# Transposed-activation refresh before each MLP: layer-norm offset staged in SBUF, with new hand-offs between the tensor, scalar and vector engines

A Trainium2 kernel in raw Bass, reviewed for correctness before it was run.

## The reference

~~~python
import math
import jax, jax.numpy as jnp
from jax import lax
import numpy as np
D_MODEL = 2048
BATCH = 1
SEQ = 256
DEPTH = 2
N_MIXERS = 2
SSD_EXPAND = 2
D_INNER = SSD_EXPAND * D_MODEL
HEAD_DIM = 64
N_HEADS = D_INNER // HEAD_DIM
N_GROUPS = 8
HEADS_PER_GROUP = N_HEADS // N_GROUPS
D_STATE = 128
CONV_WIDTH = 5
CHUNK = 128
D_BC = N_GROUPS * D_STATE
D_XBC = D_INNER + 2 * D_BC
D_IN_PROJ = D_INNER + D_XBC + 2 * N_HEADS
DT_MIN = 1e-3
DT_MAX = 1e-1
A_INIT_MIN = 1.0
A_INIT_MAX = 16.0
POOL_WINDOWS = (2, 4, 8, 16)
N_POOL_GROUPS = len(POOL_WINDOWS)
POOL_GROUP_DIM = D_MODEL // N_POOL_GROUPS
D_FF = 4 * D_MODEL
DEEPNORM_ALPHA = (2.0 * DEPTH) ** 0.25
DEEPNORM_BETA = (8.0 * DEPTH) ** -0.25
LN_EPS = 1e-5
RMS_EPS = 1e-5
N_SSD_LAYERS = (DEPTH + 1) // 2
N_POOL_LAYERS = DEPTH // 2
kernel_name = "bidir_ssd_pool_hybrid_deepnorm"
def layer_norm(x, g, b):
    xf = x.astype(jnp.float32)
    mu = jnp.mean(xf, axis=-1, keepdims=True)
    var = jnp.mean(jnp.square(xf - mu), axis=-1, keepdims=True)
    y = (xf - mu) * lax.rsqrt(var + LN_EPS) * g.astype(jnp.float32) + b.astype(jnp.float32)
    return y.astype(x.dtype)
def centred_depthwise_conv(x, w, bias):
    c = x.shape[-1]
    pad = CONV_WIDTH // 2
    y = lax.conv_general_dilated(
        x, w, window_strides=(1,), padding=[(pad, pad)],
        dimension_numbers=("NWC", "WIO", "NWC"), feature_group_count=c)
    return y + bias
def ssd_chunked(x, dt, A, Bm, Cm):
    b, T, g, r, p = x.shape
    n = Bm.shape[-1]
    c = T // CHUNK
    f32 = jnp.float32
    xdt = (x.astype(f32) * dt[..., None]).reshape(b, c, CHUNK, g, r, p)
    a_cs = jnp.cumsum((dt * A).reshape(b, c, CHUNK, g, r), axis=2)
    Bc = Bm.astype(f32).reshape(b, c, CHUNK, g, n)
    Cc = Cm.astype(f32).reshape(b, c, CHUNK, g, n)
    mask = jnp.tril(jnp.ones((CHUNK, CHUNK), dtype=bool))[None, None, :, :, None, None]
    seg = a_cs[:, :, :, None] - a_cs[:, :, None, :]
    decay = jnp.exp(jnp.where(mask, seg, -jnp.inf))
    scores = jnp.einsum("bclgn,bcsgn->bclsg", Cc, Bc)
    y_diag = jnp.einsum("bclsg,bclsgr,bcsgrp->bclgrp", scores, decay, xdt)
    decay_to_end = jnp.exp(a_cs[:, :, -1:] - a_cs)
    states = jnp.einsum("bclgn,bclgr,bclgrp->bcgrpn", Bc, decay_to_end, xdt)
    chunk_decay = jnp.exp(a_cs[:, :, -1])
    def step(h, inp):
        s_c, d_c = inp
        return h * d_c[..., None, None] + s_c, h
    h0 = jnp.zeros((b, g, r, p, n), f32)
    _, prev = lax.scan(step, h0, (jnp.moveaxis(states, 1, 0), jnp.moveaxis(chunk_decay, 1, 0)))
    prev = jnp.moveaxis(prev, 0, 1)
    y_off = jnp.einsum("bclgn,bcgrpn,bclgr->bclgrp", Cc, prev, jnp.exp(a_cs))
    return (y_diag + y_off).reshape(b, T, g, r, p)
def ssd_mixer(u, in_proj, conv_w, conv_b, dt_bias, a_log, d_skip, norm_w, out_proj):
    b, T, _ = u.shape
    f32 = jnp.float32
    zxbcdt = u @ in_proj
    z = zxbcdt[..., :D_INNER]
    xbc = zxbcdt[..., D_INNER:D_INNER + D_XBC]
    dt_raw = zxbcdt[..., D_INNER + D_XBC:]
    xbc = jax.nn.silu(centred_depthwise_conv(xbc, conv_w, conv_b))
    xs = xbc[..., :D_INNER].reshape(b, T, N_GROUPS, HEADS_PER_GROUP, HEAD_DIM)
    Bm = xbc[..., D_INNER:D_INNER + D_BC].reshape(b, T, N_GROUPS, D_STATE)
    Cm = xbc[..., D_INNER + D_BC:].reshape(b, T, N_GROUPS, D_STATE)
    dt = jax.nn.softplus(dt_raw.astype(f32).reshape(b, T, 2, N_GROUPS, HEADS_PER_GROUP)
                         + dt_bias.astype(f32).reshape(2, N_GROUPS, HEADS_PER_GROUP))
    A = -jnp.exp(a_log.astype(f32)).reshape(2, N_GROUPS, HEADS_PER_GROUP)
    flip = lambda t: jnp.flip(t, axis=1)
    y_fwd = ssd_chunked(xs, dt[:, :, 0], A[0], Bm, Cm)
    y_bwd = flip(ssd_chunked(flip(xs), flip(dt[:, :, 1]), A[1], flip(Bm), flip(Cm)))
    y = y_fwd + y_bwd + xs.astype(f32) * d_skip.astype(f32).reshape(N_GROUPS, HEADS_PER_GROUP)[..., None]
    gy = (y.reshape(b, T, D_INNER) * jax.nn.silu(z.astype(f32))).reshape(b, T, N_GROUPS, D_INNER // N_GROUPS)
    gy = gy * lax.rsqrt(jnp.mean(jnp.square(gy), axis=-1, keepdims=True) + RMS_EPS)
    gy = gy.reshape(b, T, D_INNER) * norm_w.astype(f32)
    return gy.astype(u.dtype) @ out_proj
def pool_mixer(u, w, bias, scale):
    b, T, _ = u.shape
    uf = u.astype(jnp.float32)
    cs = jnp.concatenate([jnp.zeros((b, 1, D_MODEL), jnp.float32), jnp.cumsum(uf, axis=1)], axis=1)
    t = jnp.arange(T)
    groups = []
    for gi, win in enumerate(POOL_WINDOWS):
        lo_c, hi_c = gi * POOL_GROUP_DIM, (gi + 1) * POOL_GROUP_DIM
        start = t - win // 2
        lo = jnp.clip(start, 0, T)
        hi = jnp.clip(start + win, 0, T)
        csg = cs[..., lo_c:hi_c]
        wsum = jnp.take(csg, hi, axis=1) - jnp.take(csg, lo, axis=1)
        cnt = (hi - lo).astype(jnp.float32)[None, :, None]
        groups.append(wsum / cnt - uf[..., lo_c:hi_c])
    m = jnp.stack(groups, axis=2).astype(u.dtype)
    y = jnp.einsum("btgc,gcd->btgd", m, w) + bias
    return y.reshape(b, T, D_MODEL) * scale
def sq_relu_mlp(u, w1, w2):
    return jnp.square(jax.nn.relu(u @ w1)) @ w2
def setup_inputs(seed: int = 0) -> dict:
    key = jax.random.key(seed)
    ks = jax.random.split(key, 20)
    f32 = jnp.float32
    nrm = lambda k, shape: jax.random.normal(k, shape, f32)
    x = nrm(ks[0], (BATCH, SEQ, D_MODEL))
    ssd_in_proj = nrm(ks[1], (N_SSD_LAYERS, D_MODEL, D_IN_PROJ)) * D_MODEL ** -0.5
    ssd_conv_w = nrm(ks[2], (N_SSD_LAYERS, CONV_WIDTH, 1, D_XBC)) * CONV_WIDTH ** -0.5
    ssd_conv_b = 0.01 * nrm(ks[3], (N_SSD_LAYERS, D_XBC))
    u_dt = jax.random.uniform(ks[4], (N_SSD_LAYERS, 2, N_HEADS), f32)
    dt0 = jnp.exp(u_dt * (math.log(DT_MAX) - math.log(DT_MIN)) + math.log(DT_MIN))
    dt0 = jnp.maximum(dt0, 1e-4)
    ssd_dt_bias = dt0 + jnp.log(-jnp.expm1(-dt0))
    ssd_A_log = jnp.log(jax.random.uniform(ks[5], (N_SSD_LAYERS, 2, N_HEADS), f32, A_INIT_MIN, A_INIT_MAX))
    ssd_D = 1.0 + 0.1 * nrm(ks[6], (N_SSD_LAYERS, N_HEADS))
    ssd_norm_w = 1.0 + 0.1 * nrm(ks[7], (N_SSD_LAYERS, D_INNER))
    ssd_out_proj = nrm(ks[8], (N_SSD_LAYERS, D_INNER, D_MODEL)) * (D_INNER ** -0.5 * DEEPNORM_BETA)
    pool_w = nrm(ks[9], (N_POOL_LAYERS, N_POOL_GROUPS, POOL_GROUP_DIM, POOL_GROUP_DIM)) * (POOL_GROUP_DIM ** -0.5 * DEEPNORM_BETA)
    pool_b = 0.01 * nrm(ks[10], (N_POOL_LAYERS, N_POOL_GROUPS, POOL_GROUP_DIM))
    pool_scale = 1.0 + 0.1 * nrm(ks[11], (N_POOL_LAYERS, D_MODEL))
    mlp_w1 = nrm(ks[12], (DEPTH, D_MODEL, D_FF)) * D_MODEL ** -0.5
    mlp_w2 = nrm(ks[13], (DEPTH, D_FF, D_MODEL)) * (D_FF ** -0.5 * DEEPNORM_BETA)
    ln_mix_g = 1.0 + 0.1 * nrm(ks[14], (DEPTH, D_MODEL))
    ln_mix_b = 0.01 * nrm(ks[15], (DEPTH, D_MODEL))
    ln_ffn_g = 1.0 + 0.1 * nrm(ks[16], (DEPTH, D_MODEL))
    ln_ffn_b = 0.01 * nrm(ks[17], (DEPTH, D_MODEL))
    return {"x": x, "ssd_in_proj": ssd_in_proj, "ssd_conv_w": ssd_conv_w, "ssd_conv_b": ssd_conv_b,
            "ssd_dt_bias": ssd_dt_bias, "ssd_A_log": ssd_A_log, "ssd_D": ssd_D, "ssd_norm_w": ssd_norm_w,
            "ssd_out_proj": ssd_out_proj, "pool_w": pool_w, "pool_b": pool_b, "pool_scale": pool_scale,
            "mlp_w1": mlp_w1, "mlp_w2": mlp_w2, "ln_mix_g": ln_mix_g, "ln_mix_b": ln_mix_b,
            "ln_ffn_g": ln_ffn_g, "ln_ffn_b": ln_ffn_b}
def reference(x, ssd_in_proj, ssd_conv_w, ssd_conv_b, ssd_dt_bias, ssd_A_log, ssd_D, ssd_norm_w,
              ssd_out_proj, pool_w, pool_b, pool_scale, mlp_w1, mlp_w2, ln_mix_g, ln_mix_b,
              ln_ffn_g, ln_ffn_b):
    for i in range(DEPTH):
        j = i // N_MIXERS
        if i % N_MIXERS == 0:
            mix = ssd_mixer(x, ssd_in_proj[j], ssd_conv_w[j], ssd_conv_b[j], ssd_dt_bias[j],
                            ssd_A_log[j], ssd_D[j], ssd_norm_w[j], ssd_out_proj[j])
        else:
            mix = pool_mixer(x, pool_w[j], pool_b[j], pool_scale[j])
        x = layer_norm(DEEPNORM_ALPHA * x + mix, ln_mix_g[i], ln_mix_b[i])
        x = layer_norm(DEEPNORM_ALPHA * x + sq_relu_mlp(x, mlp_w1[i], mlp_w2[i]), ln_ffn_g[i], ln_ffn_b[i])
    return x
_drawn_inputs = setup_inputs
def setup_inputs(seed=0):
    import zlib
    import numpy as np
    out = dict(_drawn_inputs(seed))
    spreads = {}
    factors = {'ssd_conv_b': 8.0, 'ssd_D': 2.688, 'pool_b': 8.0, 'ln_mix_b': 3.93, 'ln_ffn_b': 4.138}
    for name, (base, spread) in spreads.items():
        noise = np.random.default_rng([zlib.crc32(name.encode()), seed]).standard_normal(out[name].shape)
        drawn = base * np.exp(spread * noise) if base else spread * noise
        out[name] = __import__('jax').numpy.asarray(drawn.astype(out[name].dtype))
    for name, factor in factors.items():
        out[name] = (out[name] * factor).astype(out[name].dtype)
    return out
~~~

## The kernel before

This version passed the check below.

Parts that the change does not touch are left out, as marked.

~~~python
from contextlib import ExitStack
import concourse.bass as bass
from concourse import mybir
F32 = mybir.dt.float32
F32R = mybir.dt.float32r
ALU = mybir.AluOpType
ACT = mybir.ActivationFunctionType
P = 128
DM = 2048
T = 256
TT = T // P
DEPTH = 2
DI = 2 * DM
HD = 64
NH = DI // HD
NG = 8
HPG = NH // NG
TAPS = 5
PAD = TAPS // 2
DFF = 4 * DM
NB = 512
KT = DM // P
CT = NB // P
XS0, B0, DT0 = DI, 2 * DI, 2 * DI + 2 * NG * P
CH_B = DI // P
CK = 8
CHUNKS = DFF // (CK * P)
WINDOWS = (2, 4, 8, 16)
ALPHA = (2.0 * DEPTH) ** 0.25
EPS = 1e-5
TINY = 1e-30
MASKED = -1e30
RING = 8
RAW = 4
SUBK = 2
# ... lines 36 to 51 left out
class Bank:
    def __init__(self, tiles, free, full, need, filled, emptied):
        self.tiles, self.free, self.full = tiles, free, full
        self.need, self.filled, self.emptied = need, filled, emptied
def wait(eng, sem, pos):
    if pos.loop is None and pos.base <= 0:
        return
    eng.wait_ge(sem, pos.n)
Q_B0, S_B0 = 2, 0
Q_DT, S_DT = Q_B0 + 1, S_B0 + 8
Q_BC, S_BC = Q_DT + 1, S_DT + 2
Q_P0, S_P0 = Q_BC + 3, S_BC + 24
Q_P1, S_P1 = Q_P0 + 2, S_P0 + 16
Q_SSD, S_SSD = Q_P1 + 2, S_P1 + 16
Q_D3, S_D3 = Q_SSD + 3 * 8, S_SSD + 3 * 48
Q_M0, S_M0 = Q_D3 + 8, S_D3 + 16
Q_POOL, S_POOL = Q_M0 + 4 + 2 * (CHUNKS - 1), S_M0 + 32 * CHUNKS
Q_M1, S_M1 = Q_POOL + 4, S_POOL + 8
LAST_SSD = {0: 4, 2: 5, 3: 6, 4: 7}
TURN_BACK = 2
NORMED = [[0, 4, 4, 8, 12], [0, 4, 4, 8, 11]]
LN_BASE = [[0, 10, 20, 30], [0, 11, 21, 32]]
def build(nc, a, out):
    with ExitStack() as ctx:
        def sb(name, shape, dt=F32):
            return ctx.enter_context(nc.sbuf_tensor(name, shape, dt))
        def pb(name, shape):
            return ctx.enter_context(nc.psum_tensor(name, shape, F32))
        def sem(name):
            return ctx.enter_context(nc.semaphore(name))
# ... lines 82 to 91 left out
        lnb = sb("lnb", [P, 2, KT])
        warm = sb("warm", [P, 1])
        area_a = sb("area_a", [P, 2 * NG * T])
        bcT = area_a[:].rearrange("p (m g t) -> p m g t", m=2, g=NG)
        gb = area_a[:].rearrange("p (m n) -> p m n", m=2)
        area_b = sb("area_b", [P, 4 * TT * NB])
        quarter = [area_b[:, i * TT * NB:(i + 1) * TT * NB] for i in range(4)]
        pj = quarter[0].rearrange("p (t n) -> p t n", t=TT)
        xw = pj
        xs = quarter[1].rearrange("p (t n) -> p t n", t=TT)
        zs = quarter[2].rearrange("p (t n) -> p t n", t=TT)
        gy = quarter[3].rearrange("p (t n) -> p t n", t=TT)
        cv = quarter[3].rearrange("p (j n) -> p j n", j=CT)
        psc = area_b[:].rearrange("p (m n) -> p m n", m=2)
        area_c = sb("area_c", [P, 3 * 4 * P])
        offw = area_c[:, 2 * NB:3 * NB]
        hr = area_c[:, 0:TT * NB].rearrange("p (t n) -> p t n", t=TT)
        hr_up = area_c[:, 0:TT * NB].rearrange("p (m n) -> p m n", m=CT)
        ptmp = area_c[:, 2 * NB:3 * NB]
        dtw = area_c[:].rearrange("p (k t) -> p k t", k=6)
        area_d = sb("area_d", [P, 8 * P + CT * (T + 2 * PAD)])
        spare = [sb(f"spare{i}", [P, 8 * P]) for i in range(2)]
        low = spare[0][:].rearrange("p (m n) -> p m n", m=CT)
        unit = [a_.rearrange("p (d h l) -> p d h l", d=2, h=4)
                for a_ in (area_d[:, 0:8 * P], spare[0][:], area_c[:, 0:8 * P], spare[1][:])]
        cvin = area_d[:, 8 * P:8 * P + CT * (T + 2 * PAD)].rearrange("p (j n) -> p j n", j=CT)
        bands = area_d[:, 0:4 * TT * T].rearrange("p (w s t) -> p w s t", w=4, s=TT)
        cur = sb("cur", [P, 2, T])
        scores = sb("scores", [P, TT, TT, P])
        cols = sb("cols", [P, 4, P])
        dtv = cols[:, 0:2, :].rearrange("p k t -> p (k t)")
        convw = sb("convw", [P, (DI + 2 * NG * P) // P, TAPS])
        convb = sb("convb", [P, (DI + 2 * NG * P) // P])
        normw = sb("normw", [P, DI // P])
        dskip = sb("dskip", [P, NH])
        dtp = sb("dtp", [P, 4])
        ss = sb("ss", [P, TT, 3])
        bst = sb("bst", [P, TT, 4, 6])
        mv = sb("mv", [P, TT, 5])
        acc = [[pb(f"acc{i}{t}", [P, NB]) for t in range(TT)] for i in range(2)]
        tb = [pb(f"tb{i}", [P, NB]) for i in range(2)]
        sbk = [pb(f"sbk{i}", [P, NB]) for i in range(2)]
        alt = [tb, sbk]
        mix = tb + sbk
        up_banks = [acc[0] + acc[1], tb + sbk]
        fscr = nc.dram_tensor("f_scratch", (P, T), F32).ap()
        raw_in = [sem(f"raw_in{r}") for r in range(RAW)]
        hi_ready, lo_ready, w_used = sem("hi_ready"), sem("lo_ready"), sem("w_used")
        acc_full = [sem(f"acc_full{i}") for i in range(2)]
        acc_free = [[sem(f"acc_free{i}{t}") for t in range(TT)] for i in range(2)]
        xt_in = [sem(f"xt_in_part{c}") for c in range(4)]
        xt_hi, xt_lo, x_in = sem("xt_hi"), sem("xt_lo"), sem("x_in")
        ident_in, const_in, eps_set = sem("ident_in"), sem("const_in"), sem("eps_set")
        scores_set = sem("scores_set")
        tr_done, tr_hi, tr_lo = sem("tr_done"), sem("tr_hi"), sem("tr_lo")
        up_full, up_low, up_free, up_sq, up_hi, up_lo = (
            sem(n) for n in ("up_full", "up_low", "up_free", "up_sq", "up_hi", "up_lo"))
        alt_full = [sem(f"alt_full{i}") for i in range(2)]
        alt_free = [[sem(f"alt_free{i}{t}") for t in range(TT)] for i in range(2)]
        x_scaled, squared = sem("x_scaled"), sem("squared")
        h_tr = [sem(f"h_tr{t}") for t in range(TT)]
        h_hi = [sem(f"h_hi{t}") for t in range(TT)]
        h_lo = [sem(f"h_lo{t}") for t in range(TT)]
        ln_vec = [sem(f"ln_vec{t}") for t in range(TT)]
        ln_root = [sem(f"ln_root{t}") for t in range(TT)]
        ln_act = [sem(f"ln_act{t}") for t in range(TT)]
        x_norm = [sem(f"x_norm{t}") for t in range(TT)]
        q3_gain, x_norm_q3, t0_gain_q3 = sem("q3_gain"), sem("x_norm_q3"), sem("t0_gain_q3")
        gb_in = sem("gb_in")
        stored = sem("stored")
        dt_vec, dt_act = sem("dt_vec"), sem("dt_act")
        f_ready, f_saved, col_tr, col_done = (sem(n) for n in ("f_ready", "f_saved", "col_tr", "col_done"))
        cv_tr, cvin_full, pad_set, tap_done, cv_silu = (
            sem(n) for n in ("cv_tr", "cvin_full", "pad_set", "tap_done", "cv_silu"))
        cur_half = sem("cur_half")
        back_tr, xs_out, cur_done, sc_done, sc_out = (
            sem(n) for n in ("back_tr", "xs_out", "cur_done", "sc_done", "sc_out"))
        mask_in = [sem(f"mask_unit{u}_in") for u in range(4)]
        f_in = [sem(f"f_unit{u}_in") for u in range(4)]
        e_exp, m_part, m_done, yd_done = (sem(n) for n in ("e_exp", "m_part", "m_done", "yd_done"))
        xw_done, gy_skip, off_done, off_scaled = (
            sem(n) for n in ("xw_done", "gy_skip", "off_done", "off_scaled"))
# ... lines 174 to 198 left out
        def add_f(eng, g, u):
            t, hh = u // 2, u % 2
            for d in range(2):
                src = f_rows[d, bass.ds(g.times(HPG).n + 4 * hh, 4), t * P:(t + 1) * P]
                eng.dma_start(unit[u][:, d], src.partition_broadcast(P), accum_op=ALU.add).then_inc(f_in[u], 16)
        def narrow(sub):
            return sub.rearrange("p k (m n) -> p (k m) n", n=P)
        @block.sync
        def _(sp):
            def load(s, src, dst=None):
                wait(sp, lo_ready, s + (1 - RAW))
                r = s.slot(RAW)
                sp.dma_start(raw[:, r] if dst is None else dst(raw[:, r]), src).then_inc(raw_in[r], 16)
# ... lines 212 to 266 left out
        def _(pe):
            def rows(t):
                return slice(t * P, (t + 1) * P)
            def products(lhs, kts, t, q, s, first, last):
                bk = bank(q)
                if first:
                    wait(pe, bk.free[t], bk.need)
                dst = bk.tiles[t][:]
                for i, kt in enumerate(kts):
                    slot = (s + i // SUBK).slot(RING)
                    if t == 0 and i % SUBK == 0:
                        wait(pe, lo_ready, s + (i // SUBK + 1))
                    hi, lo = whi[:, slot, i % SUBK, :], wlo[:, slot, i % SUBK, :]
                    end = last and i == len(kts) - 1
                    pe.matmul(dst, lhs[1][:, kt, rows(t)], hi, start=first and i == 0, stop=False)
                    pe.matmul(dst, lhs[0][:, kt, rows(t)], hi, start=False, stop=False)
                    mm = pe.matmul(dst, lhs[0][:, kt, rows(t)], lo, start=False, stop=end)
                    if t == 1 and i % SUBK == SUBK - 1:
                        mm.then_inc(w_used, 1)
                    elif end:
                        mm.then_inc(bk.full, 1)
            def none(k):
                pass
            def wide(q, s, after=none, amid={}):
                for b in range(2):
                    for t in range(TT):
                        if 2 * b + t in amid:
                            n, inner = amid[2 * b + t]
                            products(xT, range(8 * b, 8 * b + n), t, q, s + 4 * b, b == 0, False)
                            inner()
                            products(xT, range(8 * b + n, 8 * b + 8), t, q, s + (4 * b + n // SUBK), False, b == 1)
                        else:
                            products(xT, range(8 * b, 8 * b + 8), t, q, s + 4 * b, b == 0, b == 1)
                        after(2 * b + t)
            def down(q, s, after=none, kts=range(CK), n=0):
                for t in range(TT):
                    products(hT, kts, t, q, s, True, True)
                    after(2 * n + t)
            def turn_x(first, t, ready, quarters=range(4)):
                for i in quarters:
                    u = first + 4 * t + i
                    ready(t, i)
                    wait(pe, tr_lo, Pos(u - 1))
                    for k in range(CT):
                        mm = pe.transpose(tb[u % 2][:, k * P:(k + 1) * P],
                                          x[:, t, (CT * i + k) * P:(CT * i + k + 1) * P], ident[:])
                    mm.then_inc(tr_done, 1)
            def by_tiles(lhs, groups, amid=None):
                for t in range(TT):
                    for j, (q, s, kts) in enumerate(groups):
                        if t == 1 and j == len(groups) - 1 and amid is not None:
                            n = len(kts) // 2 if len(kts) > 4 else 0
                            if n:
                                products(lhs, kts[:n], t, q, s, True, False)
                            amid()
                            products(lhs, kts[n:], t, q, s + n // SUBK, n == 0, True)
                        else:
                            products(lhs, kts, t, q, s, True, True)
            def wide_renewed(q, s, first, ready):
                turn_x(first, 0, ready, (2, 3))
                products(xT, range(0, 8), 0, q, s, True, False)
                pe.wait_ge(tr_lo, first + 3)
                products(xT, range(8, 12), 0, q, s + 4, False, False)
                turn_x(first, 1, ready, (0, 1))
                products(xT, range(12, 16), 0, q, s + 6, False, True)
                turn_x(first, 1, ready, (2, 3))
                products(xT, range(0, 8), 1, q, s, True, False)
                pe.wait_ge(tr_lo, first + 8)
                products(xT, range(8, 16), 1, q, s + 4, False, True)
            def warm_up(n):
                pe.wait_ge(scores_set, 1)
                for _ in range(n):
                    pe.matmul(sbk[0][:], scores[:, 0, 0, :], scores[:].rearrange("p t m n -> p (t m n)"), start=True, stop=True)
# ... lines 340 to 369 left out
            def score(g):
                pe.wait_ge(cur_done, (g + 1).n)
                wait(pe, gy_lo, g.times(4))
                for t in range(TT):
                    mm = pe.matmul(sbk[1][:, t * T:(t + 1) * T], cur[:, 0, rows(t)], cur[:, 1, :], start=True, stop=True)
# ... lines 375 to 382 left out
            def diag(g, u):
# ... lines 384 to 391 left out
                mm.then_inc(yd_done, 1)
            def off(g, t):
                if t == 0:
                    pe.wait_ge(sc_out, (g + 1).n)
# ... lines 396 to 479 left out
            def up(u, s):
                for i in range(KT // SUBK):
                    slot = (s + i).slot(RING)
                    wait(pe, lo_ready, s + (i + 1))
                    for m in range(CT):
                        for j in range(SUBK):
# ... lines 486 to 539 left out
            def pool_x(g):
# ... lines 541 to 546 left out
                for u in (2 * g, 2 * g + 1):
                    pe.wait_ge(tr_lo, 8 + u - 3)
                    for k in range(2):
                        ch = 2 * u + k
# ... lines 551 to 566 left out
            for g, (q, s, kts) in enumerate(pool_groups):
                if g < 3:
                    pool_x(g + 1)
                pe.wait_ge(tr_lo, 8 + 2 * g + 2)
                products(xT, kts, 0, q, s, True, True)
            for q, s, kts in pool_groups[:3]:
# ... lines 573 to 575 left out
            products(xT, kts, 1, q, s, True, True)
            mlp(Q_M1, S_M1, 1, 2, 16)
        @block.scalar
        def _(act):
            def split_hi(s):
                r = s.slot(RAW)
                act.wait_ge(raw_in[r], Pos(16 * (s.base // RAW + 1), 16 * s.step // RAW, s.loop).n)
                wait(act, w_used, s + (1 - RING))
                act.copy(whi[:, s.slot(RING)], raw[:, r]).then_inc(hi_ready, 1)
            def none(k):
                pass
            def blocks(s, n, subs, after=none, done=0):
                for b in range(n):
                    for i in range(subs):
                        if subs * b + i >= done:
                            split_hi(s + (subs * b + 4 + i))
                    for t in range(TT):
                        after(2 * b + t)
            def full(q, t, s_end):
                if t == 0:
                    act.wait_ge(acc_full[q.slot(2)], q.half().n)
                else:
                    act.wait_ge(w_used, s_end.n)
            def out_of_psum(q, t, s_end, dst, func, width=NB):
                full(q, t, s_end)
                act.activation(dst, acc[q.slot(2)][t][:, 0:width], func).then_inc(acc_free[q.slot(2)][t], 1)
            def hi_x(first, t, quarters=range(4)):
                for i in quarters:
                    u = first + 4 * t + i
                    act.wait_ge(tr_done, u + 1)
                    for k in range(CT):
                        kt = CT * i + k
                        hi = act.activation(xT[0][:, kt, t * P:(t + 1) * P], tb[u % 2][:, k * P:(k + 1) * P],
                                            ACT.Identity, bias=lnb[:, first // 16, kt:kt + 1])
                    hi.then_inc(tr_hi, 1)
            def pj_evac(q, s_end, t):
                out_of_psum(q, t, s_end, pj[:, t, :], ACT.Copy)
            def cvin_fill(k):
                act.wait_ge(cv_tr, (k + 1).n)
                for t in range(TT):
                    act.copy(cvin[:, :, PAD + t * P:PAD + (t + 1) * P],
                             tb[t][:].rearrange("p (j n) -> p j n", j=CT)).then_inc(cvin_full, 1)
            def silu_cv(k, dst):
                act.wait_ge(tap_done, (k + 1).times(TAPS * CT).n)
                act.activation(dst, cv[:], ACT.Silu).then_inc(cv_silu, 1)
            def decay(g, u):
                t, hh = u // 2, u % 2
                act.wait_ge(f_in[u], (g + 1).times(32).n)
                for d in range(2):
                    for h in range(4):
                        ex = act.activation(unit[u][:, d, h, :], unit[u][:, d, h, :], ACT.Exp,
                                            bias=cols[:, t, bass.ds(g.times(HPG).n + d * NH + 4 * hh + h, 1)])
                    ex.then_inc(e_exp, 1)
            def next_masks(g, units):
                if g.loop is None and g.base == NG - 1:
                    return
                for u in units:
                    act.wait_ge(yd_done, (g.times(4) + (u + 1)).n)
                    load_mask(act, u)
            def gy_high(g):
                act.wait_ge(gy_tr, (g + 1).n)
                for k in range(CT):
                    w = normw[:, bass.ds(g.times(CT).n + k, 1)]
                    act.activation(hT[0][:, CT * g.slot(2) + k, :], sbk[k // 2][:, (k % 2) * T:(k % 2 + 1) * T],
                                   ACT.Copy, scale=w).then_inc(gy_hi, 1)
            def chain(g, k, zq=None, z_end=None):
                if k == 0:
                    cvin_fill(g + 4)
                elif k == 1:
                    silu_cv(g + 4, cv[:])
                    act.wait_ge(sc_done, (g + 1).n)
                    wait(act, off_done, g.times(2))
                    wait(act, m_done, g.times(4))
                    act.copy(scores[:].rearrange("p t j n -> p (t j n)"), sbk[1][:]).then_inc(sc_out, 1)
                    decay(g, 0)
                elif k == 2:
                    decay(g, 1)
                    act.wait_ge(back_tr, (g + 1).n)
                    wait(act, yd_done, g.times(4))
                    wait(act, xw_done, g.times(2))
                    wait(act, gy_skip, g.times(2))
                    for t in range(TT):
                        act.copy(xs[:, t, :], tb[t][:]).then_inc(xs_out, 1)
                elif k == 3:
                    wait(act, gated, g.times(2))
                    wait(act, sumsq, g.times(2))
                    out_of_psum(zq, 0, z_end, zs[:, 0, :], ACT.Copy)
                    split_hi(z_end + 4)
# ... lines 664 to 686 left out
            def xs_group(q, s, g, prior=None, prior_z=None, done=0):
                def after(k):
                    if k == 2:
                        wait(act, off_done, g.times(2) + -1)
                        pj_evac(q, s + 8, 0)
                    if k == 3:
# ... lines 693 to 696 left out
                    if k == 3:
                        wait(act, off_done, g.times(2))
                        pj_evac(q, s + 8, 1)
                        split_hi(s + 14)
# ... lines 701 to 710 left out
            def dt_steps(k):
                if k == 0:
# ... lines 713 to 722 left out
                    act.activation(dtw[0:h, 4, 0:P], f[0:h, 0:P], ACT.Exp, scale=-1.0,
                                   bias=f[0:h, P - 1:P]).then_inc(dt_act, 1)
                    act.activation(dtw[h:P, 4, 0:P], f[h:P, P:T], ACT.Exp, scale=-1.0,
                                   bias=f[h:P, P:P + 1]).then_inc(dt_act, 1)
                    act.activation(dtw[0:h, 4, P:T], f[0:h, P:T], ACT.Exp).then_inc(dt_act, 1)
                    act.activation(dtw[h:P, 4, P:T], f[h:P, 0:P], ACT.Exp).then_inc(dt_act, 1)
                elif k == 2:
                    act.wait_ge(col_tr, 1)
                    act.copy(cols[:], tb[0][:].rearrange("p (k n) -> p k n", k=4)).then_inc(col_done, 1)
            def scale_x(t):
                act.wait_ge(x_in, 16 * TT)
                act.activation(x[:, t, :], x[:, t, :], ACT.Copy, scale=ALPHA).then_inc(x_scaled, 1)
            for c in range(4):
                act.wait_ge(xt_in[c], 16)
                act.copy(xT[0][:, CT * c:CT * (c + 1), :], xt_raw[:, CT * c:CT * (c + 1), :]).then_inc(xt_hi, 1)
                split_hi(Pos(S_B0 + 2 * c))
                split_hi(Pos(S_B0 + 2 * c + 1))
# ... lines 740 to 792 left out
            def norm(i, t):
                act.wait_ge(ln_vec[t], LN_BASE[t][i] + 5)
                act.activation(mv[:, t, 2:3], mv[:, t, 1:2], ACT.Sqrt, bias=eps[:]).then_inc(ln_root[t], 1)
                act.wait_ge(ln_vec[t], LN_BASE[t][i] + 7)
                for j in range(4):
# ... lines 798 to 800 left out
            def quick_norm(i):
                act.wait_ge(ln_vec[1], LN_BASE[1][i] + 5)
                act.activation(mv[:, 1, 2:3], mv[:, 1, 1:2], ACT.Sqrt, bias=eps[:]).then_inc(ln_root[1], 1)
                act.wait_ge(ln_vec[1], LN_BASE[1][i] + 8)
                act.activation(x[:, 1, 3 * NB:], x[:, 1, 3 * NB:], ACT.Identity, bias=mv[:, 1, 4:5],
# ... lines 806 to 824 left out
            def hi_h(u, t):
                act.wait_ge(h_tr[t], (u + 1).n)
                kt = CT * u.slot(2)
                act.copy(hT[0][:, kt:kt + CT, t * P:(t + 1) * P],
                         tb[t][:].rearrange("p (k n) -> p k n", k=CT)).then_inc(h_hi[t], 1)
            def first_chunk(q, s, u):
                hidden(q, s + 8, u, 0)
# ... lines 832 to 845 left out
            def low_up(u, s_end):
                for m in range(CT):
                    if m < CT - 1:
                        act.wait_ge(up_full, (u.times(CT - 1) + (m + 1)).n)
                    else:
                        act.wait_ge(w_used, s_end.n)
                    act.copy(low[:, m, :], up_banks[u.slot(2)][m][:, T:2 * T]).then_inc(up_low, 1)
            def hi_up(u):
                for h in range(2):
                    kt = CT * u.slot(2) + 2 * h
                    act.wait_ge(up_sq, (u.times(2) + (h + 1)).n)
                    act.copy(hT[0][:, kt:kt + 2, :], hr_up[:, 2 * h:2 * h + 2, :]).then_inc(up_hi, 1)
            def mlp_chunk(s, u, last=False):
                blocks(s, 2, 4)
# ... lines 860 to 884 left out
            act.wait_ge(ln_vec[1], LN_BASE[1][1] + 5)
            act.activation(mv[:, 1, 2:3], mv[:, 1, 1:2], ACT.Sqrt, bias=eps[:]).then_inc(ln_root[1], 1)
            for j in range(4):
                cs = slice(j * NB, (j + 1) * NB)
                act.wait_ge(ln_vec[1], LN_BASE[1][1] + 7 + j)
                act.activation(x[:, 1, cs], x[:, 1, cs], ACT.Copy, scale=mv[:, 1, 3:4]).then_inc(ln_act[1], 1)
            def hi_pool(g):
                for u in (2 * g, 2 * g + 1):
                    act.wait_ge(tr_done, 8 + u + 1)
                    act.copy(xT[0][:, 2 * u:2 * u + 2, :],
                             mix[u % 4][:].rearrange("p (k n) -> p k n", k=2)).then_inc(tr_hi, 1)
            hi_pool(0)
            split_hi(Pos(S_POOL + 4))
# ... lines 898 to 902 left out
            hi_pool(3)
            renew_x(2, Pos(S_M1), 16)
            mlp(Q_M1, S_M1, 1)
            norm(3, 0)
            quick_norm(3)
        @block.vector
        def _(dve):
            def split_lo(s):
                r, slot = s.slot(RAW), s.slot(RING)
                dve.wait_ge(hi_ready, (s + 1).n)
                dve.tensor_tensor(wlo[:, slot], raw[:, r], whi[:, slot].bitcast(F32), ALU.subtract).then_inc(lo_ready, 1)
            def none(k):
                pass
            def blocks(s, n, subs, after=none, done=0):
                for b in range(n):
                    for i in range(subs):
                        if subs * b + i >= done:
                            split_lo(s + (subs * b + 4 + i))
                    for t in range(TT):
                        after(2 * b + t)
            def full(q, t, s_end):
                if t == 0:
                    dve.wait_ge(bank(q).full, bank(q).filled.n)
                else:
                    dve.wait_ge(w_used, s_end.n)
            def lo_of(dst, src, hi, done):
                dve.tensor_tensor(dst, src, hi.bitcast(F32), ALU.subtract).then_inc(done, 1)
            def lo_x(first, t, i):
                u = first + 4 * t + i
                dve.wait_ge(tr_hi, u + 1)
                for k in range(CT):
                    kt, ts = CT * i + k, slice(t * P, (t + 1) * P)
                    lo = dve.scalar_tensor_tensor(xT[1][:, kt, ts], tb[u % 2][:, k * P:(k + 1) * P],
                                                  lnb[:, first // 16, kt:kt + 1], xT[0][:, kt, ts].bitcast(F32),
                                                  ALU.add, ALU.subtract)
                lo.then_inc(tr_lo, 1)
            def add_x(q, s_end, t, n, first=None, norm=False):
                full(q, t, s_end)
                bk = bank(q)
                cs, free = slice(n * NB, (n + 1) * NB), bk.free[t]
                if first is not None:
                    dve.wait_ge(x_norm[t], NORMED[t][first] + n + 1)
                    dve.scalar_tensor_tensor(x[:, t, cs], x[:, t, cs], ALPHA, bk.tiles[t][:],
                                             ALU.mult, ALU.add).then_inc(free, 1)
                else:
                    dve.tensor_tensor(x[:, t, cs], x[:, t, cs], bk.tiles[t][:], ALU.add).then_inc(free, 1)
                if norm:
                    dve.wait_ge(free, bk.emptied.n)
                    stats(t, n)
            def stats(t, n):
                dve.bn_stats(bst[:, t, n, :], x[:, t, n * NB:(n + 1) * NB]).then_inc(ln_vec[t], 1)
            def down(q, s, n, after=none, subs=4, first=None, norm=False, done=0):
                def both(t):
                    add_x(q, s + subs, t, n, first, norm)
                    after(2 * n + t)
                blocks(s, 1, subs, both, done)
            def set_pads():
                dve.memset(cvin[:, :, 0:PAD], 0.0).then_inc(pad_set, 1)
                dve.memset(cvin[:, :, PAD + T:PAD + T + PAD], 0.0).then_inc(pad_set, 1)
            def convolve(k, ch):
                dve.wait_ge(cvin_full, (k.times(2) + 2).n)
                n = k.times(TAPS * CT)
                for tap in range(TAPS):
                    for j in range(CT):
                        w = convw[:, bass.ds(ch.n + j, 1), tap]
                        src = cvin[:, j, tap:tap + T]
                        if tap == 0:
                            dve.tensor_scalar(cv[:, j, :], src, w, convb[:, bass.ds(ch.n + j, 1)],
                                              ALU.mult, ALU.add).then_inc(tap_done, 1)
                        else:
                            dve.wait_ge(tap_done, (n + (CT * (tap - 1) + j + 1)).n)
                            dve.scalar_tensor_tensor(cv[:, j, :], src, w, cv[:, j, :],
                                                     ALU.mult, ALU.add).then_inc(tap_done, 1)
            def gy_low(g):
                for k in range(CT):
# ... lines 978 to 980 left out
                    dve.scalar_tensor_tensor(hT[1][:, kt, :], sbk[k // 2][:, (k % 2) * T:(k % 2 + 1) * T], w,
                                             hT[0][:, kt, :].bitcast(F32), ALU.mult, ALU.subtract).then_inc(gy_lo, 1)
            def weigh_scores(g, u):
                t, n = u // 2, g.times(4) + (u + 1)
                dve.wait_ge(e_exp, n.times(2).n)
                dve.tensor_tensor(unit[u][:, 0], unit[u][:, 0], unit[u][:, 1], ALU.add).then_inc(m_part, 1)
                dve.wait_ge(sc_out, (g + 1).n)
                dve.wait_ge(m_part, n.n)
                dve.tensor_tensor(unit[u][:, 0], unit[u][:, 0], scores[:, t, t, :].unsqueeze(1).to_broadcast([P, 4, P]),
                                  ALU.mult).then_inc(m_done, 1)
            def add_off(g, t):
# ... lines 992 to 997 left out
                dve.wait_ge(gy_skip, (g.times(2) + (o + 1)).n)
                dve.tensor_tensor(gy[:, o, :], gy[:, o, :], offw, ALU.add).then_inc(gy_off, 1)
            def chain(g, k):
                if k == 0:
                    wait(dve, gy_tr, g)
                    convolve(g + 4, g.times(CT))
                elif k == 4:
                    weigh_scores(g, 2)
                    dve.wait_ge(yd_done, (g.times(4) + 2).n)
                    dve.wait_ge(gy_skip, (g.times(2) + 1).n)
                    dve.tensor_tensor(gy[:, 0, :], gy[:, 0, :], sbk[0][:], ALU.add).then_inc(gy_yd, 1)
                elif k == 5:
                    weigh_scores(g, 3)
                    add_off(g, 0)
                elif k == 6:
                    dve.wait_ge(yd_done, (g.times(4) + 4).n)
                    dve.wait_ge(gy_off, (g.times(2) + 1).n)
                    dve.tensor_tensor(gy[:, 1, :], gy[:, 1, :], sbk[0][:], ALU.add).then_inc(gy_yd, 1)
                    dve.wait_ge(gy_yd, (g.times(2) + 1).n)
                    add_off(g, 1)
# ... lines 1018 to 1052 left out
            def dt_steps(k):
# ... lines 1054 to 1059 left out
                dve.wait_ge(dt_act, 1)
                dve.tensor_scalar(dtw[:, 1, :], dtw[:, 0, :], 1.0, None, ALU.add).then_inc(dt_vec, 1)
                dve.wait_ge(dt_vec, 4)
                dve.tensor_scalar(dtw[:, 4, :], dtw[:, 1, :], -1.0, TINY, ALU.add, ALU.add).then_inc(dt_vec, 1)
                dve.wait_ge(dt_vec, 5)
                dve.reciprocal(dtw[:, 4, :], dtw[:, 4, :]).then_inc(dt_vec, 1)
                dve.wait_ge(dt_vec, 6)
                dve.wait_ge(dt_act, 3)
                dve.scalar_tensor_tensor(dtw[:, 3, :], dtw[:, 3, :], TINY, dtw[:, 4, :], ALU.add, ALU.mult).then_inc(dt_vec, 1)
                dve.wait_ge(dt_vec, 7)
                dve.tensor_tensor(dtw[:, 3, :], dtw[:, 3, :], dtw[:, 0, :], ALU.mult).then_inc(dt_vec, 1)
                dve.wait_ge(dt_vec, 8)
                dve.tensor_tensor(dtw[:, 2, :], dtw[:, 2, :], dtw[:, 3, :], ALU.add).then_inc(dt_vec, 1)
                dve.tensor_scalar(dtp[:, 3:4], dtp[:, 2:3], -1.0, None, ALU.mult).then_inc(dt_vec, 1)
                dve.wait_ge(dt_vec, 10)
                dve.tensor_scalar(dtw[:, 0, :], dtw[:, 2, :], dtp[:, 3:4], None, ALU.mult).then_inc(dt_vec, 1)
                dve.wait_ge(dt_vec, 11)
                for t in range(TT):
                    for fwd in (True, False):
# ... lines 1079 to 1081 left out
                        if not fwd:
                            a_, f = a_[:, ::-1], f[:, ::-1]
                        dve.tensor_tensor_scan(f, one, a_, 0.0, ALU.mult, ALU.add).then_inc(f_ready, 1)
                dve.wait_ge(dt_act, 4)
                dve.wait_ge(f_ready, 4)
                dve.tensor_tensor(dtw[:, 1, :], dtw[:, 1, :], dtw[:, 3, :], ALU.subtract).then_inc(dt_vec, 1)
                dve.wait_ge(dt_act, 8)
                dve.tensor_tensor(dtw[0:h, 4, 0:P], dtw[0:h, 4, 0:P], dtw[0:h, 2, 0:P], ALU.mult).then_inc(dt_vec, 1)
# ... lines 1090 to 1105 left out
            def quick_norm(i):
                def centre(j):
                    cs = slice(j * NB, (j + 1) * NB)
                    dve.scalar_tensor_tensor(x[:, 1, cs], x[:, 1, cs], mv[:, 1, 0:1], gb[:, 0, cs],
                                             ALU.subtract, ALU.mult).then_inc(ln_vec[1], 1)
                mean_var(i, 1)
                dve.wait_ge(gb_in, 32 * (i + 1))
# ... lines 1113 to 1119 left out
                for j in range(3):
# ... lines 1121 to 1124 left out
                    dve.scalar_tensor_tensor(x[:, 1, cs], x[:, 1, cs], mv[:, 1, 3:4], gb[:, 1, cs],
                                             ALU.mult, ALU.add).then_inc(x_norm[1], 1)
            def quick_gain():
                def centre(j):
                    cs = slice(j * NB, (j + 1) * NB)
                    dve.scalar_tensor_tensor(x[:, 1, cs], x[:, 1, cs], mv[:, 1, 0:1], gb[:, 0, cs],
                                             ALU.subtract, ALU.mult).then_inc(ln_vec[1], 1)
                mean_var(1, 1)
                dve.wait_ge(gb_in, 32 * 2)
# ... lines 1134 to 1188 left out
            def square_up(u):
                for m in range(CT):
                    src = up_banks[u.slot(2)][m]
                    dve.wait_ge(up_low, (u.times(CT) + (m + 1)).n)
                    dve.tensor_tensor(hr_up[:, m, :], src[:, 0:T], low[:, m, :], ALU.add).then_inc(up_free, 1)
                    if m % 2 == 1:
                        h = hr_up[:, m - 1:m + 1, :]
# ... lines 1196 to 1250 left out
            dve.wait_ge(w_used, S_DT + 2)
            dve.tensor_scalar(dtv, acc[Q_DT % 2][0][:, 0:T], dtp[:, 0:1], None, ALU.add).then_inc(
                acc_free[Q_DT % 2][0], 1)
            split_lo(Pos(S_DT + 8))
# ... lines 1255 to 1301 left out
            def lo_pool(g):
                for u in (2 * g, 2 * g + 1):
                    dve.wait_ge(tr_hi, 8 + u + 1)
                    lo_of(xT[1][:, 2 * u:2 * u + 2, :], mix[u % 4][:].rearrange("p (k n) -> p k n", k=2),
                          xT[0][:, 2 * u:2 * u + 2, :], tr_lo)
# ... lines 1307 to 1314 left out
            def pooled(g, t):
                q, cs = Pos(Q_POOL + g), slice(g * NB, (g + 1) * NB)
                full(q, t, Pos(S_POOL + 2 * g + 2))
                wait(dve, pool_added, Pos(4 * t + g))
                dve.tensor_tensor(ptmp, acc[q.slot(2)][t][:], psc[:, 0, cs], ALU.mult).then_inc(
                    acc_free[q.slot(2)][t], 1)
                dve.wait_ge(pool_bias, 2 * g + t + 1)
                dve.wait_ge(acc_free[q.slot(2)][t], (q.half() + 1).n)
                dve.scalar_tensor_tensor(x[:, t, cs], x[:, t, cs], ALPHA, ptmp, ALU.mult, ALU.add).then_inc(pool_added, 1)
                dve.wait_ge(pool_added, 4 * t + g + 1)
                stats(t, g)
# ... lines 1326 to 1450 left out
def kernel(**inputs):
# ... lines 1452 to 1481 left out
    aps = {k: nc.dram_tensor(f"in_{k}", v.shape, mybir.dt.from_np(v.dtype), kind="ExternalInput").ap()
           for k, v in arrays.items()}
    out = nc.dram_tensor("out", (T, DM), F32, kind="ExternalOutput").ap()
# ... lines 1485 to 1488 left out
~~~

## The change

After a layer norm, x is transposed through two PSUM banks, the layer-norm bias is added, and the result is split into a rounded high part and a low remainder. The change lets the scalar engine add the bias once into a staging buffer, `offset_x`, laid over `spare[1]`. The high part becomes one copy and the low part one subtraction, in place of four small instructions each. The PSUM bank is released as soon as the staged copy exists, through the new semaphore `tr_off`, so the tensor engine can transpose the next quarter sooner.

~~~diff
--- before.py
+++ after.py
@@ -118,8 +118,9 @@
         bands = area_d[:, 0:4 * TT * T].rearrange("p (w s t) -> p w s t", w=4, s=TT)
         cur = sb("cur", [P, 2, T])
         scores = sb("scores", [P, TT, TT, P])
         cols = sb("cols", [P, 4, P])
+        offset_x = [spare[1][:, i * NB:(i + 1) * NB] for i in range(2)]
         dtv = cols[:, 0:2, :].rearrange("p k t -> p (k t)")
         convw = sb("convw", [P, (DI + 2 * NG * P) // P, TAPS])
         convb = sb("convb", [P, (DI + 2 * NG * P) // P])
         normw = sb("normw", [P, DI // P])
@@ -139,8 +140,9 @@
         hi_ready, lo_ready, w_used = sem("hi_ready"), sem("lo_ready"), sem("w_used")
         acc_full = [sem(f"acc_full{i}") for i in range(2)]
         acc_free = [[sem(f"acc_free{i}{t}") for t in range(TT)] for i in range(2)]
         xt_in = [sem(f"xt_in_part{c}") for c in range(4)]
+        tr_off = sem("tr_off")
         xt_hi, xt_lo, x_in = sem("xt_hi"), sem("xt_lo"), sem("x_in")
         ident_in, const_in, eps_set = sem("ident_in"), sem("const_in"), sem("eps_set")
         scores_set = sem("scores_set")
         tr_done, tr_hi, tr_lo = sem("tr_done"), sem("tr_hi"), sem("tr_lo")
@@ -305,9 +307,10 @@
             def turn_x(first, t, ready, quarters=range(4)):
                 for i in quarters:
                     u = first + 4 * t + i
                     ready(t, i)
-                    wait(pe, tr_lo, Pos(u - 1))
+                    if u - first > 1:
+                        pe.wait_ge(tr_off, first // 2 + u - first - 1)
                     for k in range(CT):
                         mm = pe.transpose(tb[u % 2][:, k * P:(k + 1) * P],
                                           x[:, t, (CT * i + k) * P:(CT * i + k + 1) * P], ident[:])
                     mm.then_inc(tr_done, 1)
@@ -602,13 +605,18 @@
             def hi_x(first, t, quarters=range(4)):
                 for i in quarters:
                     u = first + 4 * t + i
                     act.wait_ge(tr_done, u + 1)
+                    if u - first > 1:
+                        act.wait_ge(tr_lo, u - 1)
                     for k in range(CT):
                         kt = CT * i + k
-                        hi = act.activation(xT[0][:, kt, t * P:(t + 1) * P], tb[u % 2][:, k * P:(k + 1) * P],
-                                            ACT.Identity, bias=lnb[:, first // 16, kt:kt + 1])
-                    hi.then_inc(tr_hi, 1)
+                        off = act.activation(offset_x[u % 2][:, k * P:(k + 1) * P], tb[u % 2][:, k * P:(k + 1) * P],
+                                             ACT.Identity, bias=lnb[:, first // 16, kt:kt + 1])
+                    off.then_inc(tr_off, 1)
+                    act.wait_ge(tr_off, first // 2 + u - first + 1)
+                    act.copy(xT[0][:, CT * i:CT * (i + 1), t * P:(t + 1) * P],
+                             offset_x[u % 2].rearrange("p (k n) -> p k n", k=CT)).then_inc(tr_hi, 1)
             def pj_evac(q, s_end, t):
                 out_of_psum(q, t, s_end, pj[:, t, :], ACT.Copy)
             def cvin_fill(k):
                 act.wait_ge(cv_tr, (k + 1).n)
@@ -929,14 +937,10 @@
                 dve.tensor_tensor(dst, src, hi.bitcast(F32), ALU.subtract).then_inc(done, 1)
             def lo_x(first, t, i):
                 u = first + 4 * t + i
                 dve.wait_ge(tr_hi, u + 1)
-                for k in range(CT):
-                    kt, ts = CT * i + k, slice(t * P, (t + 1) * P)
-                    lo = dve.scalar_tensor_tensor(xT[1][:, kt, ts], tb[u % 2][:, k * P:(k + 1) * P],
-                                                  lnb[:, first // 16, kt:kt + 1], xT[0][:, kt, ts].bitcast(F32),
-                                                  ALU.add, ALU.subtract)
-                lo.then_inc(tr_lo, 1)
+                part = (slice(None), slice(CT * i, CT * (i + 1)), slice(t * P, (t + 1) * P))
+                lo_of(xT[1][part], offset_x[u % 2].rearrange("p (k n) -> p k n", k=CT), xT[0][part], tr_lo)
             def add_x(q, s_end, t, n, first=None, norm=False):
                 full(q, t, s_end)
                 bk = bank(q)
                 cs, free = slice(n * NB, (n + 1) * NB), bk.free[t]
~~~

## The check

The check is the build for the chip, then a run in the instruction-level simulator with its race detector on. The run must end, and the outputs must be finite and agree with the reference within bounds. The ways it can end:

A. it passes
B. a data race: two accesses to the same memory (SBUF, PSUM or DRAM) that nothing orders, a PSUM bank conflict among them
C. a semaphore race: a wait that different increments can meet, or an increment or clear that is not ordered with a wait and can change what the wait sees
D. deadlock or hang: instructions wait on each other for ever, whether the build finds the cycle, the simulator stops, or the run times out
E. NaN or inf turns up in an output or on the way
F. wrong values: finite, but they differ from the reference by more than the check allows
G. a read of memory that was never written or still holds another tile's data, or an access out of bounds
H. the build refuses the kernel: no space, an operand or instruction that the hardware rules do not allow, or a check of the builder such as low-precision accumulation
I. the chip stops the program with an error

## The review, before the run

**Staging buffer.** `offset_x` is two 512-column halves of `spare[1]` (1024 columns), so it fits. The only other visible user is `unit[3]` in the SSD phase, last read by the tensor engine in `diag`. The scalar engine first writes it after `act.wait_ge(tr_done, u + 1)`, raised later on that same in-order engine. Safe, unless an elided line uses `spare[1]`.

**Reuse of a half.** Quarter u overwrites what quarter u-2 left. `act.wait_ge(tr_lo, u - 1)` means u-1 low parts are done, so `lo_x(u-2)` has read it. That `lo_x` waited on `tr_hi`, so the copy is finished too. For `first=16`, u=16 and 17 skip the wait, but `tr_done` 17 comes after the pool's `pe.wait_ge(tr_lo, 8 + 2 * g + 2)`, which is 16 at g=3. Safe.

**Same-engine read after write.** `act.wait_ge(tr_off, first // 2 + u - first + 1)` gives 1..8 for `first=0` and 9..16 for `first=16`. There is one increment per quarter, from one engine. Counts match.

**PSUM banks.** Quarter u overwrites `tb[u % 2]` after `tr_off` reaches `first // 2 + u - first - 1`, so the bias pass of u-2 is done. `lo_x` on the vector engine no longer reads `tb`. For u=16 and 17, the tr_lo≥16 wait already covers the pool's use of both banks. Safe.

**Deadlock.** The scalar engine's new `tr_lo` wait was already implied: the old transpose of u waited for the same count. The tensor engine now waits for an earlier event than before. No new cycle.

**Shapes and numerics.** Both views are [128, 4, 128]. The bias is added once in fp32, and the high and low parts come from the same staged value. Safe.

**xT, read by the tensor engine.** This deserves the least trust. `products` waits for weights (`lo_ready`) and a free accumulator, never for `xT`. In `wide_renewed` the only explicit `xT` waits are `first + 3` and `first + 8`. The remaining reads were covered by the removed line `wait(pe, tr_lo, Pos(u - 1))` in `turn_x`. With `first=0`:

- `turn_x(first, 0, ready, (2, 3))` ended with tr_lo≥2, so quarters 0 and 1 had both parts in `xT`. `products(xT, range(0, 8), 0, ...)` reads exactly those.
 - Now it ends with tr_off≥2, which says that quarter 1 is in `offset_x`.
 - The copy of quarter 1 into `xT[0]` comes after that increment, and its write to `xT[1]` comes after that copy. The scalar engine has no `tr_lo` wait at u=0 or 1, so no low part reaches the tensor engine this way.
- `products(xT, range(12, 16), 0, ...)` needs tr_lo≥4. The last transpose before it is u=5, which now waits tr_off≥4. Through the scalar engine's wait at u=3 that implies tr_lo≥2, and the explicit wait gives 3. These waits leave quarter 3 uncovered.
- `products(xT, range(0, 8), 1, ...)` needs tr_lo≥6. u=7 waits tr_off≥6, which implies tr_lo≥4 through the scalar engine's wait at u=5. `products` takes no `lo_ready` wait at t=1.

Other cover was considered. `lo_ready` for s..s+3 comes from splits issued four sub-blocks ahead (`s + (subs * b + 4 + i)`), hence before these `lo_x` calls. `bk.free` concerns the previous accumulator contents. The elided `ready` appears to wait for normalised x, which precedes the transpose. None visibly orders the write to `xT` before the matmul.

The matmuls therefore read `xT[0]` and `xT[1]` unordered with the scalar copy and the vector subtraction. `xT` holds older finite values, so the likely first report is the race detector's, not NaN. An elided wait on `tr_lo` would rescue it.

Chances: A 5%, B 88%, C 1%, D 1%, E 0.5%, F 3%, G 0.5%, H 0.5%, I 0.5%.

Forecast: B

## The result

The version failed with a data race.

~~~text
RaceCondition: Single-core race (core 0)
READ(xT) without proper synchronization with prior op WRITE(xT) which is DVE instruction #759, but this READ is only synchronized with DVE instructions through #758.
Prior Instruction I-10898 : DVE TensorTensor wait:S[tr_hi]>=5 out=[dt.float32r@xT_set+384:[[8192, 128], [512, 4], [1, 128]]] in=[dt.float32@spare1_set:[[1024, 128], [1, 512]], dt.float32@xT_set+128:[[8192, 128], [512, 4], [1, 128]]] op=AluOpType.subtract  update:S[tr_lo]++1
Current Instruction I-3554 :  PE Matmult wait:S[acc_free11]>=21 out=[dt.float32@acc11_set:[[512, 128], [1, 512]]] in=[dt.float32r@whi_set+2048:[[8192, 128], [1, 512]], dt.float32r@xT_set+384:[[8192, 128], [1, 128]]] start_tensor_calc=True stop_tensor_calc=False tile_size=(128, 128) tile_position=(0, 0) 
~~~

## The repair

A later version passed the same check. Against the failing version:

~~~diff
--- before.py
+++ after.py
@@ -321,24 +321,27 @@
                             n = len(kts) // 2 if len(kts) > 4 else 0
                             if n:
                                 products(lhs, kts[:n], t, q, s, True, False)
                             amid()
                             products(lhs, kts[n:], t, q, s + n // SUBK, n == 0, True)
                         else:
                             products(lhs, kts, t, q, s, True, True)
             def wide_renewed(q, s, first, ready):
                 turn_x(first, 0, ready, (2, 3))
+                pe.wait_ge(tr_lo, first + 2)
                 products(xT, range(0, 8), 0, q, s, True, False)
                 pe.wait_ge(tr_lo, first + 3)
                 products(xT, range(8, 12), 0, q, s + 4, False, False)
                 turn_x(first, 1, ready, (0, 1))
+                pe.wait_ge(tr_lo, first + 4)
                 products(xT, range(12, 16), 0, q, s + 6, False, True)
                 turn_x(first, 1, ready, (2, 3))
+                pe.wait_ge(tr_lo, first + 6)
                 products(xT, range(0, 8), 1, q, s, True, False)
                 pe.wait_ge(tr_lo, first + 8)
                 products(xT, range(8, 16), 1, q, s + 4, False, True)
             def warm_up(n):
                 pe.wait_ge(scores_set, 1)
                 for _ in range(n):
                     pe.matmul(sbk[0][:], scores[:, 0, 0, :], scores[:].rearrange("p t m n -> p (t m n)"), start=True, stop=True)
             def first_group():
                 for c in range(4):
~~~

## Which parts matter

Each of these was run through the same check:

- only the part of the repair at lines 330 to 330 (from `products(xT, range(0, 8), 0, q, s, True, False)`) of the failing version: failed with a data race, as before
- only the part of the repair at lines 334 to 336 (from `products(xT, range(12, 16), 0, q, s + 6, False, True)`) of the failing version: passed the check

## Why

**The fault.** `turn_x` used to hold `wait(pe, tr_lo, Pos(u - 1))`. That line did two jobs. It freed the PSUM bank `tb[u % 2]` for the next transpose. It also proved to the tensor engine that quarters up to u-2 were in `xT`, because `lo_x` raises `tr_lo` after both halves are written. The change replaced it with `pe.wait_ge(tr_off, first // 2 + u - first - 1)`. `tr_off` rises when the biased quarter reaches `offset_x`, before the `act.copy` into `xT[0]` and before the subtraction into `xT[1]`. The bank is still protected; the new wait no longer proves that `xT` holds quarters up to u-2.

**The reported pair.** The writer waits `S[tr_hi]>=5`, and `lo_x` waits for `u + 1`, so u is 4: `first=0`, t=1, i=0. Its output `xT_set+384` with step 512 and count 4 is the low half of row tile 1 for kt 0 to 3.

The reader also starts at `xT_set+384`, with `start_tensor_calc=True`. It waits `acc_free11` for 21 and reads `whi_set+2048`, which is slot 2. `Q_M0` is 43, an odd number whose half is 21. `S_M0` is 226, and 226 mod 8 is 2. So the reader is the first matmul of `products(xT, range(0, 8), 1, q, s, True, False)` in the first MLP.

**The count.** That call needs quarters 4 and 5, so `tr_lo` of 6. Just before it, the transpose of u=7 waits for `tr_off` of 6, meaning quarter 5 is staged. The scalar engine staged u=5 after `act.wait_ge(tr_lo, u - 1)`, which is 4. Only the low parts of quarters 0 to 3 are thus proved. At t=1 `products` takes no `lo_ready` wait that could add more. The old line waited for 6 at u=7. The tool agrees: the read is ordered through #758, and the write is #759.

**The repair.** The two waits at lines 334 to 336, `first + 4` and `first + 6`, pass the check without the third. By the counts, `pe.wait_ge(tr_lo, first + 6)` covers the reported read. `first + 4` covers `range(12, 16)`, which reads quarter 3, where the nearest explicit wait gives `first + 3`. This cures the reported race. `tr_lo` is raised after the data lands, and these are the counts the old wait gave at u=5 and u=7. Transposes still proceed on `tr_off`.

The wait `first + 2` alone left the failure as before, and the check passes without it. It restores the old count at u=3 but does not remove this race.

**Not settled.** No run separates `first + 4` from `first + 6`; whether `first + 6` alone would pass is not run. What orders the first read, `products(xT, range(0, 8), 0, q, s, True, False)`, is also open. One candidate is its `lo_ready` waits, if the vector engine issues some of those splits after `lo_x` of quarters 0 and 1. It is also open whether #758 is the low part of quarter 3 or another instruction after it.

## On a chip

Yes, it could do harm: the tensor engine could multiply old `xT` contents and give finite wrong sums with no error. The Trainium skill, "Trainium Architecture — The Big Picture", says that engines run in parallel, synchronise only through semaphores, and that unsynchronised access to the same memory is a real hazard. Whether the timing on a chip would let the read come first is not shown; the tool labels the write as the prior instruction.

## The review in hindsight

The forecast was right, and its third bullet names the reported read. The deciding step was to treat the removed `wait(pe, tr_lo, Pos(u - 1))` as the guard of `xT` as well as of the PSUM banks. It then worked out that u=7 "waits tr_off≥6, which implies tr_lo≥4" where 6 was needed. Noting that "`products` takes no `lo_ready` wait at t=1" closed the last visible way out for that read.

One flaw is real. The first bullet treated the `range(0, 8)` read at t=0 as unordered in the same way. The paragraph after the bullets set aside the `lo_ready` waits because splits run "four sub-blocks ahead (`s + (subs * b + 4 + i)`), hence before these `lo_x` calls". That formula is from `blocks`. It does not fix the order of `split_lo` and `lo_x` on the vector queue around the renewal of `xT`. The check passed without a `first + 2` wait, so the check found no race in that read. The wait for the second bullet, on `range(12, 16)`, was only run together with `first + 6`.

## What to carry to other kernels

When a semaphore wait is replaced by an earlier event, list every later instruction, on that engine and on engines that wait for it, that relied on the old wait, not only the one it stands beside. A wait that frees a buffer may also be the only proof that data derived from that buffer has arrived. For each such reader, count what the new event proves, through other engines' waits as well, against what the read needs. If the earlier event is wanted for the buffer, put a wait on the old semaphore, at the count that reader needs, directly before each reader of the derived data that is left uncovered.
